# A change to a kernel

A Trainium2 kernel in Tile for eight cores. Each change is traced through the code before it is run; then its result is given, and at the end why.

## The inputs

From the reference program:

~~~python
D_MODEL = 1024
BATCH = 1
SEQ = 256
DEPTH = 1
MIX_WIDTH = D_MODEL
HEAD_DIM = 64
RWKV_WIDTH = MIX_WIDTH // 2
RWKV_HEADS = RWKV_WIDTH // HEAD_DIM
MOBA_WIDTH = MIX_WIDTH - RWKV_WIDTH
MOBA_HEADS = MOBA_WIDTH // HEAD_DIM
DECAY_LORA = 64
ICLR_LORA = 64
GATE_LORA = 128
DECAY_SCALE = math.exp(-0.5)
GN_EPS = 64e-5
MOBA_BLOCK = 256
MOBA_TOPK = 3
MOBA_Q_CHUNK = 32
MEM_LEN = 256
XATTN_HEADS = 4
XATTN_HEAD_DIM = D_MODEL // XATTN_HEADS
D_FF = 4 * D_MODEL
NORM_EPS = 1e-6
RWKV_IN = 3 * RWKV_WIDTH + DECAY_LORA + ICLR_LORA + GATE_LORA
MOBA_IN = 3 * MOBA_WIDTH
IN_WIDTH = RWKV_IN + MOBA_IN
kernel_name = "hymba_rwkv7_moba_xattn_sqrelu"
_drawn_inputs = setup_float32
def setup_float32(seed: int = 0) -> dict:
    key = jax.random.key(0)
    ks = jax.random.split(key, 26)
    L = DEPTH
    f32 = jnp.float32
    nrm = lambda k, shape, s: jax.random.normal(k, shape, f32) * s
    return {
        "x": nrm(ks[0], (BATCH, SEQ, D_MODEL), 1.0),
        "mem": nrm(ks[1], (BATCH, MEM_LEN, D_MODEL), 1.0),
        "norm_mix": 1.0 + nrm(ks[2], (L, D_MODEL), 0.02),
        "w_in": nrm(ks[3], (L, D_MODEL, IN_WIDTH), D_MODEL ** -0.5),
        "rwkv_mu": jax.random.uniform(ks[4], (L, RWKV_IN), f32),
        "rwkv_w0": jax.random.uniform(ks[5], (L, RWKV_WIDTH), f32, -3.0, 1.0),
        "rwkv_w_up": nrm(ks[6], (L, DECAY_LORA, RWKV_WIDTH), 0.1 * DECAY_LORA ** -0.5),
        "rwkv_a0": nrm(ks[7], (L, RWKV_WIDTH), 0.1),
        "rwkv_a_up": nrm(ks[8], (L, ICLR_LORA, RWKV_WIDTH), 0.1 * ICLR_LORA ** -0.5),
        "rwkv_g_up": nrm(ks[9], (L, GATE_LORA, RWKV_WIDTH), GATE_LORA ** -0.5),
        "rwkv_k_k": 0.85 + nrm(ks[10], (L, RWKV_WIDTH), 0.02),
        "rwkv_k_a": 1.0 + nrm(ks[11], (L, RWKV_WIDTH), 0.02),
        "rwkv_r_k": nrm(ks[12], (L, RWKV_HEADS, HEAD_DIM), 0.1),
        "rwkv_ln_w": 1.0 + nrm(ks[13], (L, RWKV_WIDTH), 0.02),
        "rwkv_ln_b": nrm(ks[14], (L, RWKV_WIDTH), 0.01),
        "w_mix_out": nrm(ks[15], (L, MIX_WIDTH, D_MODEL), MIX_WIDTH ** -0.5),
        "norm_xattn": 1.0 + nrm(ks[16], (L, D_MODEL), 0.02),
        "norm_mem": 1.0 + nrm(ks[17], (L, D_MODEL), 0.02),
        "w_xq": nrm(ks[18], (L, D_MODEL, D_MODEL), D_MODEL ** -0.5),
        "w_xkv": nrm(ks[19], (L, D_MODEL, 2 * D_MODEL), D_MODEL ** -0.5),
        "w_xo": nrm(ks[20], (L, D_MODEL, D_MODEL), D_MODEL ** -0.5),
        "norm_ffn": 1.0 + nrm(ks[21], (L, D_MODEL), 0.02),
        "w_ff1": nrm(ks[22], (L, D_MODEL, D_FF), D_MODEL ** -0.5),
        "w_ff2": nrm(ks[23], (L, D_FF, D_MODEL), D_FF ** -0.5),
        "norm_final": 1.0 + nrm(ks[24], (D_MODEL,), 0.02),
    }
def setup_float32(seed=0):
    import zlib
    import numpy as np
    out = dict(_drawn_inputs(seed))
    spreads = {}
    factors = {'norm_mix': 3.729,
     'rwkv_w_up': 8.0,
     'rwkv_a0': 3.055,
     'rwkv_a_up': 3.557,
     'rwkv_k_k': 200.0,
     'rwkv_k_a': 6.699,
     'rwkv_ln_w': 49.143,
     'rwkv_ln_b': 172.425,
     'norm_xattn': 8.0,
     'norm_mem': 8.0,
     'norm_ffn': 16.98,
     'norm_final': 23.547}
    for name, (base, spread) in spreads.items():
        noise = np.random.default_rng([zlib.crc32(name.encode()), seed]).standard_normal(out[name].shape)
        drawn = base * np.exp(spread * noise) if base else spread * noise
        out[name] = __import__('jax').numpy.asarray(drawn.astype(out[name].dtype))
    for name, factor in factors.items():
        out[name] = (out[name] * factor).astype(out[name].dtype)
    return out
def setup_inputs():
    return {k: jnp.asarray(v).astype(jnp.bfloat16) for k, v in setup_float32(0).items()}
~~~

## The kernel

This version passes the check below. Parts that the changes do not touch are left out, as marked.

~~~python
import math
import numpy as np
import ml_dtypes
from concourse import mybir, bass
BF = mybir.dt.bfloat16
F32 = mybir.dt.float32
ACT = mybir.ActivationFunctionType
ALU = mybir.AluOpType
AX = mybir.AxisListType
GROUPS = [list(range(8))]
EPS = 1e-6
GN_EPS = 64e-5
SDEC = 0.5 * math.exp(-0.5)
def input_shard_spec():
    a = ("core_a", "core_b", "hbm")
    return {
# ... lines 17 to 27 left out
        "w_xo": (None, ("core_a", "core_b"), None),
        "w_ff1": (None, None, a),
        "w_ff2": (None, a, None),
    }
def _consts():
# ... lines 33 to 40 left out
    obd = blk(64)
    late = [obd, 0.5 * lev(1), 0.5 * up.T, 0.5 * upi, up, upi] + [lev(l) + eye for l in range(2, 8)]
    late = np.concatenate(late, axis=1)
    t = i % 32
    g = (t[:, None] == t[None, :]).astype(np.float32)
    caus = np.where(i[None, :] <= i[:, None], 0.0, -1e30).astype(np.float32)
    r = np.arange(8)
    sel = (r[None, None, :] == 4 * r[None, :2, None] + (i // 32)[:, None, None]).astype(np.float32).reshape(128, 16)
    f = np.concatenate([g, caus, eye - obd / 64, sel], axis=1)
    bf = ml_dtypes.bfloat16
    return eye.astype(bf), eye, late.astype(bf), f
def kernel(tc, ins, outs):
    nc = tc.nc
    pid = nc.sync.partition_id()
    eye_np, eyef_np, late_np, f_np = _consts()
    c_eye = nc.inline_tensor(eye_np, name="ceye")
# ... lines 57 to 70 stand in the diff
        STT = nc.vector.scalar_tensor_tensor
        act = nc.scalar.activation
        w_in = ins["w_in"]
        mu = ins["rwkv_mu"]
        hd = pid // 2
        xt = S([128, 2, 1024], BF, "xt")
        ident = S([128, 128], BF, "ident")
        identf = S([128, 128], F32, "identf")
# ... lines 79 to 82 left out
        wh = {}
        def load_head(nm, base):
            wh[nm] = S([128, 8, 64], BF, "w_" + nm)
            nc.sync.dma_start(
                out=wh[nm][:],
                in_=w_in[0, :, bass.ds(pid * 64 + base, 64)].rearrange("(k p) n -> p k n", p=128))
        nc.sync.dma_start(out=xt[:, 0, :], in_=ins["x"][0, 0:128, :])
        nc.sync.dma_start(out=xt[:, 1, :], in_=ins["x"][0, 128:256, :])
        nc.scalar.dma_start(out=ident[:], in_=c_eye[:, :])
        nc.scalar.dma_start(out=nmix[:], in_=ins["norm_mix"][0].rearrange("(k p) -> k p", p=128))
        nc.scalar.dma_start(out=identf[:], in_=c_eyef[:, :])
        nc.sync.dma_start(
            out=prow[0:3, 0:64],
            in_=mu[0, 0:1536].rearrange("(a b) -> a b", b=512)[:, bass.ds(pid * 64, 64)])
# ... lines 97 to 104 left out
        gup = S([128, 64], BF, "gup")
        nmem = S([8, 128], BF, "nmem")
# ... lines 107 to 112 left out
        nhalf = S([128, 2], F32, "nhalf")
        nc.vector.memset(nhalf[:], -0.5)
        uT = S([128, 8, 257], BF, "uT")
# ... lines 116 to 120 left out
        rsf = S([128, 257], F32, "rsf")
# ... lines 122 to 126 left out
        nc.sync.dma_start(out=prow2[0:1, 0:64], in_=ins["rwkv_r_k"][0])
        for i, n in enumerate(("rwkv_ln_w", "rwkv_ln_b")):
            nc.sync.dma_start(out=prow2[1 + i:2 + i, 0:64], in_=ins[n][0:1, :])
        nc.sync.dma_start(out=nmem[:], in_=ins["norm_mem"][0].rearrange("(k p) -> k p", p=128))
# ... lines 131 to 137 left out
        gmat, caus, cbd = cf[:, 0:128], cf[:, 128:256], cf[:, 256:384]
        sel = cf[:, 384:400].rearrange("p (a r) -> p a r", r=8)
        obd, m_z1, m_lo, m_rb = late[:, 0, :], late[:, 1, :], late[:, 2, :], late[:, 3, :]
        m_k = late[:, 4:6, :]
        wmqk = S([128, 8, 2, 64], BF, "wmqk")
        wmv = S([128, 8, 64], BF, "wmv")
        for i in range(2):
            nc.sync.dma_start(
                out=wmqk[:, :, i, :],
                in_=w_in[0, :, bass.ds(pid * 64 + 1792 + 512 * i, 64)].rearrange("(k p) n -> p k n", p=128))
        nc.sync.dma_start(
            out=wmv[:], in_=w_in[0, :, bass.ds(pid * 64 + 2816, 64)].rearrange("(k p) n -> p k n", p=128))
        memt = S([128, 2, 1024], BF, "memt")
        nc.sync.dma_start(out=memt[:], in_=ins["mem"][0].rearrange("(b p) n -> p b n", p=128))
        wxq = S([128, 8, 256], BF, "wxq")
        nc.sync.dma_start(out=wxq[:], in_=ins["w_xq"][0].rearrange("(k p) n -> p k n", p=128))
        wmix = S([128, 8, 1024], BF, "wmix")
        for i in range(2):
# ... lines 156 to 161 stand in the diff
                out=xres[32 * j:32 * j + 32, :], in_=ins["x"][0, bass.ds(pid * 32, 32), 256 * j:256 * j + 256])
        gains = {}
        def load_gain(n):
            g = S([128, 256], BF, "g_" + n)
            src = ins[n][0] if n != "norm_final" else ins[n]
            for j in range(4):
                nc.sync.dma_start(
# ... lines 169 to 187 stand in the diff
            tc.add_manual_dep(
                d.ins, inst.ins.name,
                mybir.DependencyInfo(mybir.DependencyClass.Sync, mybir.DependencyReason.DATA), reason="dma order")
        def col(t, i):
            return t[:, i:i + 1]
# ... lines 193 to 195 left out
        def heat(n):
            pw = PX("pwarm")
            for _ in range(n):
                mm(pw[:, 0:256], lhsT=warm[:, 0:128], rhs=warm[:], start=True, stop=True)
        def powm(x, name, n):
            r = S([128, n], F32, name)
            nc.gpsimd.tensor_tensor(out=r[:], in0=x, in1=nhalf[:, 0:n], op=ALU.pow)
            return r
        heat(16)
        psn = PS("psn", BF)
        nc.tensor.transpose(psn[:, 0:8], nmix[:], ident[0:8, 0:8])
# ... lines 207 to 210 left out
        rsx = S([128, 2], F32, "rsx")
        for b in range(2):
            junk = S([128, 1024], BF, f"xjunk{b}")
            act(out=junk[:], in_=xt[:, b, :], func=ACT.Square, accum_out=ssx[:, b:b + 1])
        def x_rs(b):
            TS(out=msx[:, b:b + 1], in0=ssx[:, b:b + 1], scalar1=1.0 / 1024, scalar2=EPS, op0=ALU.mult, op1=ALU.add)
# ... lines 217 to 223 stand in the diff
            if k < 6:
                TS(out=uT[:, k, 1:257], in0=pt[:, 0:256], scalar1=col(gT, k), scalar2=None, op0=ALU.mult)
            else:
                act(out=uT[:, k, 1:257], in_=pt[:, 0:256], func=ACT.Copy, scale=col(gT, k))
# ... lines 228 to 230 left out
                x_rs(1)
        nc.gpsimd.tensor_copy(out=prow[0:9, 64:128], in_=prow[0:9, 0:64])
# ... lines 233 to 239 stand in the diff
                    mm(ps[64 * c:64 * c + 64, 0:129], lhsT=w[:, k, :], rhs=uT[:, k, 128 * c:128 * c + 129],
                       start=(k == 0), stop=(k == 7))
            return ps
        def mix_a(ps, n, rst, name):
            zs = S([128, n + 1], F32, "zs_" + name)
            TT(out=zs[:], in0=ps[:, 0:n + 1], in1=rst[:, 0:n + 1], op=ALU.mult)
            return zs
        def mix_b(zs, i, n, dt, name):
            t = S([128, n], F32, "mt_" + name)
            m = S([128, n], dt, "m_" + name)
            act(out=t[:], in_=zs[:, 1:n + 1], func=ACT.Copy, scale=col(OM, i))
            return t, m
        def mix_c(zs, tm, i, n):
            t, m = tm
            STT(out=m[:], in0=zs[:, 0:n], scalar=col(P, i), in1=t[:], op0=ALU.mult, op1=ALU.add)
            return m
        pz_k = zcp(wh["k"], "k")
        prs = PX("prs")
        for b in range(2):
            mm(prs[:, 128 * b:128 * b + 128], lhsT=rsx[:, b:b + 1].broadcast_to([128, 128]), rhs=identf[:],
               start=True, stop=True)
        psp_ = PX("pspar", BF)
        nc.tensor.transpose(psp_[:, 0:9], prow[:], ident[0:9, 0:9])
        P = S([128, 13], F32, "P")
# ... lines 264 to 267 left out
        nc.scalar.copy(out=rscp[0:64, 1:129], in_=prs[0:64, 0:128])
        nc.vector.tensor_copy(out=P[:, 0:9], in_=psp_[:, 0:9])
        nc.gpsimd.tensor_scalar(out=OM[:, 0:5], in0=P[:, 0:5], scalar1=-1.0, scalar2=1.0, op0=ALU.mult, op1=ALU.add)
        nc.gpsimd.tensor_scalar(out=HP[:, 5:9], in0=P[:, 5:9], scalar1=0.5, scalar2=None, op0=ALU.mult)
        nc.gpsimd.tensor_scalar(out=C0[:], in0=HP[:, 8:9], scalar1=-1.0, scalar2=1.0, op0=ALU.mult, op1=ALU.add)
        nc.scalar.copy(out=rsf[:, 1:257], in_=prs[:, 0:256])
        pz_wd = zcp(wl[:, :, 0:64], "wd")
        pz_ad = zcp(wl[:, :, 64:128], "ad")
# ... lines 276 to 278 left out
        mk = mix_c(zs_k, mtk, 1, 128)
        mtwd = mix_b(zs_wd, 3, 128, F32, "wd")
        zs_ad = mix_a(pz_ad, 128, rscp, "ad")
        sq = S([128, 128], BF, "sq")
# ... lines 283 to 295 stand in the diff
            x = S([128, 2], F32, name + "_x")
            TS(out=x[:], in0=p2[:, 0:2], scalar1=a, scalar2=b, op0=op0, op1=op1)
            return powm(x[:], name + "_r", 2)
# ... lines 299 to 306 stand in the diff
        twd = S([128, 128], BF, "twd")
        act(out=twd[:], in_=mwd[:], func=ACT.Tanh)
        mad = mix_c(zs_ad, mtad, 4, 128)
        psw = PS("psw")
        mm(psw[:, 0:128], lhsT=wupbd[:], rhs=twd[:], start=True, stop=True)
        psa = PS("psa")
        mm(psa[:, 0:128], lhsT=aupbd[:], rhs=mad[:], start=True, stop=True)
        th = S([128, 128], F32, "th")
        act(out=th[:], in_=psw[:, 0:128], func=ACT.Tanh, scale=0.5, bias=col(HP, 5))
        zs_r = mix_a(pz_r, 128, rscp, "r")
# ... lines 317 to 322 stand in the diff
        zs_v = mix_a(pz_v, 128, rscp, "v")
        mtr = mix_b(zs_r, 0, 128, F32, "r")
        nc.vector.tensor_tensor_scan(
            out=cs[:, 1:129], data0=ones[:], data1=th[:], initial=0.0, op0=ALU.add, op1=ALU.add)
        cb = S([128, 2], F32, "cb")
        TS(out=cb[:, 0:1], in0=cs[:, 64:65], scalar1=SDEC, scalar2=None, op0=ALU.mult)
        TS(out=cb[:, 1:2], in0=cs[:, 64:65], scalar1=-SDEC, scalar2=None, op0=ALU.mult)
# ... lines 330 to 332 left out
        act(out=EW[:], in_=cs[:], func=ACT.Exp, scale=-SDEC, bias=cb[:, 0:1])
        act(out=EWi[:], in_=cs[:, 1:129], func=ACT.Exp, scale=SDEC, bias=cb[:, 1:2])
        act(out=emid[:], in_=cs[:, 64:65], func=ACT.Exp, scale=-SDEC)
        kkn = S([128, 128], F32, "kkn")
        STT(out=kkn[:], in0=mk[:], scalar=col(P, 7), in1=inv[:, 0:128], op0=ALU.mult, op1=ALU.mult)
        b2 = S([128, 128], F32, "b2")
        STT(out=b2[:], in0=ta[:], scalar=1.0, in1=kkn[:], op0=ALU.add, op1=ALU.mult)
        ar = S([128, 2, 128], BF, "ar")
        STT(out=ar[:, 0, :], in0=kkn[:], scalar=-1.0, in1=EW[:, 0:128], op0=ALU.mult, op1=ALU.mult)
        be = S([128, 128], BF, "be")
        TT(out=be[:], in0=b2[:], in1=EWi[:], op=ALU.mult)
        ka = S([128, 128], F32, "ka")
        nc.gpsimd.tensor_scalar(out=ka[:], in0=ta[:], scalar1=col(HP, 8), scalar2=C0[:], op0=ALU.mult, op1=ALU.add)
        kp = S([128, 128], F32, "kp")
        nc.gpsimd.tensor_tensor(out=kp[:], in0=mk[:], in1=ka[:], op=ALU.mult)
        kap = S([128, 128], BF, "kap")
        nc.gpsimd.tensor_tensor(out=kap[:], in0=kp[:], in1=EWi[:], op=ALU.mult)
        mtv = mix_b(zs_v, 2, 128, F32, "v")
        mr = mix_c(zs_r, mtr, 0, 128)
        TT(out=ar[:, 1, :], in0=mr[:], in1=EW[:, 1:129], op=ALU.mult)
        Z1, M, RB, RA = [None] * 2, [None] * 2, [None] * 2, [None] * 2
        pas, pks, AKRK = [], [], []
        for c in range(2):
# ... lines 356 to 362 stand in the diff
            TT(out=z[:], in0=pas[c][:, 128:256], in1=m_z1, op=ALU.mult)
            Z1[c] = z
            m = S([128, 128], BF, f"m0_{c}")
            TT(out=m[:], in0=pas[c][:, 0:128], in1=m_lo, op=ALU.mult)
            M[c] = m
        mv = mix_c(zs_v, mtv, 2, 128)
        zs_gd = mix_a(pgd, 256, rsf, "gd")
        nc.gpsimd.tensor_copy(out=prow2[0:3, 64:128], in_=prow2[0:3, 0:64])
        psp2 = PS("pspar2", BF)
        nc.tensor.transpose(psp2[:, 0:4], prow2[:], ident[0:4, 0:4])
        nc.vector.tensor_copy(out=P[:, 9:13], in_=psp2[:, 0:4])
        nc.gpsimd.tensor_scalar(
# ... lines 375 to 388 stand in the diff
            k_ = S([128, 2, 128], BF, f"akrk_{c}")
# ... lines 390 to 396 stand in the diff
        glw = S([128, 128], F32, "glw")
# ... lines 398 to 403 stand in the diff
            for c in range(2):
                if l < 7:
                    pA = PS(f"pA{c}_{l}")
                    mm(pA[:, 0:128], lhsT=ident[:], rhs=ident[:], start=True, stop=False)
                    if l == 1:
                        mm(pA[:, 0:128], lhsT=M[c][:], rhs=ident[:], start=False, stop=False)
# ... lines 410 to 412 left out
                    nIZ[c] = S([128, 128], BF, f"iz{c}_{l + 1}")
                    TT(out=nIZ[c][:], in0=pA[:, 0:128], in1=late[:, 4 + l + 1, :], op=ALU.mult)
                if l < 6:
                    pB = PS(f"pB{c}_{l}")
                    if l == 1:
                        mm(pB[:, 0:128], lhsT=ident[:], rhs=M[c][:], start=True, stop=False)
# ... lines 419 to 421 left out
                    nM[c] = S([128, 128], BF, f"m{c}_{l}")
                    nc.scalar.copy(out=nM[c][:], in_=pB[:, 0:128])
            if l == 1:
                for c in range(2):
                    p0 = PS(f"pr{c}")
                    mm(p0[:, 0:64], lhsT=AKRK[c][:, 0, :], rhs=Vt[:, c, :], start=True, stop=True)
                    nc.scalar.copy(out=RA[c][:, 0:64], in_=p0[:, 0:64])
            for c in range(2):
                w = 64 * (c + 1)
                pC = PS(f"pC{c}_{l}")
                if l == 1:
                    mm(pC[:, 0:w], lhsT=ident[:], rhs=RA[c][:], start=True, stop=False)
# ... lines 434 to 436 left out
                nRA[c] = S([128, w], BF, f"ra{c}_{l}")
                if c == 0:
                    nc.vector.tensor_copy(out=nRA[c][:], in_=pC[:, 0:w])
# ... lines 440 to 452 stand in the diff
                nc.gpsimd.tensor_scalar(
                    out=bks[:, 1, :], in0=kap[:], scalar1=EW[:, 128:129], scalar2=None, op0=ALU.mult)
            if l == 5:
                pbk = PS("pbk", BF)
                for i in range(2):
# ... lines 458 to 463 stand in the diff
        ST = S([128, 64], BF, "ST")
        TS(out=ST[64:128, :], in0=pst[64:128, 0:64], scalar1=emid[64:128, :], scalar2=None, op0=ALU.mult)
        ph = PS("ph")
        mm(ph[64:128, 0:128], lhsT=RA[1][:, 64:128], rhs=RB[1][:], start=True, stop=True)
        HT = S([128, 128], BF, "HT")
        TT(out=HT[64:128, :], in0=ph[64:128, 0:128], in1=ar[64:128, 1, :], op=ALU.add)
        py = PS("py")
        mm(py[0:64, 0:128], lhsT=Vt[:, 0, :], rhs=AKRK[0][:, 1, :], start=True, stop=False)
        mm(py[0:64, 0:128], lhsT=RA[0][:], rhs=RB[0][:], start=False, stop=True)
# ... lines 473 to 651 stand in the diff
                yall[:], ysend[:].rearrange("p (s f) -> p s f", f=32),
                remote_sem=cc.sems[0], rearrange="R p S f -> S p R f")
            cc.wait_inc(cc.sems[0], inc, acquire=[yall[:]])
        def project(lhs, w, name):
            ps = PS("pj_" + name)
            for k in range(8):
                for j in range(4):
                    mm(ps[32 * j:32 * j + 32, 0:256], lhsT=lhs(k), rhs=w[:, k, 256 * j:256 * j + 256],
                       start=(k == 0), stop=(k == 7))
            return ps
        def mean_sq(h, name, out=None):
            junk = S([128, 256], BF, name + "_j")
            part = S([128, 1], F32, name + "_part")
            act(out=junk[:], in_=h[:], func=ACT.Square, accum_out=part[:])
            pt = PS(name + "_pt")
            mm(pt[:, 0:1], lhsT=gmat, rhs=part[:], start=True, stop=True)
            ms = None
            if out is None:
                ms = S([128, 1], F32, name + "_ms")
                out = ms[:]
            TS(out=out, in0=pt[:, 0:1], scalar1=1.0 / 1024, scalar2=EPS, op0=ALU.mult, op1=ALU.add)
            return ms
        def turned(src, name):
            pt = PS(name + "_ptr", BF)
            for hh in range(2):
                nc.tensor.transpose(pt[:, 128 * hh:128 * hh + 128], src[:, 128 * hh:128 * hh + 128], ident[:])
            return pt
        def turn(src, name, eng):
            pt = turned(src, name)
            o = S([128, 2, 4, 32], BF, name + "_T")
            nc.vector.tensor_copy(out=o[:], in_=pt[:, 0:256].rearrange("p (h j t) -> p h j t", h=2, j=4))
            return o
        def gained(h, n):
            o = S([128, 256], BF, "hg_" + n)
            TT(out=o[:], in0=h[:], in1=gains[n][:], op=ALU.mult)
# ... lines 687 to 699 stand in the diff
        hpay = S([128, 256], BF, "hpay")
        pht = turned(gained(h1, "norm_xattn"), "hT")
        ms1 = mean_sq(h1, "n1")
        nc.vector.tensor_copy(
            out=hpay[:, 0:256].rearrange("p (t j h) -> p h j t", j=4, h=2),
# ... lines 705 to 710 stand in the diff
            inc0 = cc.remote_dma_broadcast_einops(
                mall[:], ms1[:], remote_sem=cc.sems[0], repeat="R p f -> S p R f")
# ... lines 713 to 715 left out
            cc.wait_inc(cc.sems[1], inc, acquire=[hall[:]])
        msel = S([128, 2, 8], F32, "msel")
# ... lines 718 to 724 stand in the diff
        rst = powm(mst[:], "rst", 2)
        r16 = S([128, 2], F32, "r16")
# ... lines 727 to 730 left out
        for tt in range(2):
            psx = PS(f"psx{tt}")
            for k in range(8):
                mm(psx[:, 0:256], lhsT=hl(tt, k), rhs=QK[:, k, :], start=(k == 0), stop=(k == 7))
            xmx = S([128, 1], F32, f"xmx{tt}")
            nc.vector.tensor_reduce(out=xmx[:], in_=psx[:, 0:256], axis=AX.X, op=ALU.max, negate=True)
            nb = S([128, 1], F32, f"nb{tt}")
            TT(out=nb[:], in0=xmx[:], in1=r16[:, tt:tt + 1], op=ALU.mult)
            xe = S([128, 256], F32, f"xe{tt}")
            xsm = S([128, 1], F32, f"xsm{tt}")
            act(out=xe[:], in_=psx[:, 0:256], func=ACT.Exp, bias=nb[:], scale=r16[:, tt:tt + 1], accum_out=xsm[:])
            xri = S([128, 1], F32, f"xri{tt}")
            nc.vector.reciprocal(out=xri[:], in_=xsm[:])
            en = S([128, 256], BF, f"en{tt}")
            TS(out=en[:], in0=xe[:], scalar1=xri[:], scalar2=None, op0=ALU.mult)
            pe_ = turned(en, f"eT{tt}")
            nc.scalar.copy(out=eT[:, :, tt, :], in_=pe_[:, 0:256].rearrange("p (m t) -> p m t", m=2))
        xpart = S([128, 8, 128], BF, "xpart")
        for tt in range(2):
            pxo = PS(f"pxo{tt}")
            for s_ in range(4):
                for mb in range(2):
# ... lines 753 to 770 left out
        TT(out=h2[:], in0=pxs[:, 0:256], in1=h1[:], op=ALU.add)
# ... lines 772 to 774 left out
        nc.vector.reciprocal(out=rq2[:], in_=ms2[:])
# ... lines 776 to 834 left out
~~~

## The check

Each version is built for the chip and then run in the instruction-level simulator with its race detector on. The run must end, and the outputs must be finite and agree with the reference within bounds. A version can fail by a data race, a semaphore race, a deadlock, NaN or inf, wrong values, a read of memory that it has not written, or a refusal by the build. The simulator fills memory that was never written with NaN and refuses most reads of bytes that still belong to an earlier tile. Tile gives a tile its slot at its first write; tiles of one tag take their slots in the order in which the code first writes them, while other ready work may be reordered; a deadlock over slots is found when the kernel is built.

## Change 1, to the kernel above

~~~diff
--- before.py
+++ after.py
@@ -57,14 +57,16 @@
     c_eyef = nc.inline_tensor(eyef_np, name="ceyef")
     c_late = nc.inline_tensor(late_np, name="clate")
     c_f = nc.inline_tensor(f_np, name="cfp")
-    with tc.sbuf_pool(name="sb", bufs=1) as sb, tc.psum_pool(name="psp", bufs=6) as pp, \
-            tc.psum_pool(name="psq", bufs=2) as pq_:
+    with tc.sbuf_pool(name="sb", bufs=1) as sb, tc.psum_pool(name="psp", bufs=4) as pp, \
+            tc.psum_pool(name="psq", bufs=2) as pq_, tc.psum_pool(name="psm", bufs=2) as pm_:
         def S(shape, dt, name):
             return sb.tile(shape, dt, name=name)
         def PS(name, dt=F32):
             return pp.tile([128, 512 if dt == F32 else 1024], dt, name=name, tag="ps")
         def PX(name, dt=F32):
             return pq_.tile([128, 512 if dt == F32 else 1024], dt, name=name, tag="px")
+        def PM(name, dt=F32):
+            return pm_.tile([128, 512 if dt == F32 else 1024], dt, name=name, tag="pm")
         mm = nc.tensor.matmul
         TT = nc.vector.tensor_tensor
         TS = nc.vector.tensor_scalar
@@ -156,6 +158,22 @@
             nc.sync.dma_start(
                 out=wmix[64 * i:64 * i + 64, :, :],
                 in_=ins["w_mix_out"][0, 512 * i:512 * i + 512, :].rearrange("(r p) n -> p r n", p=64))
+        wxk = S([128, 8, 256], BF, "wxk")
+        wxv = S([128, 8, 256], BF, "wxv")
+        wxo = S([128, 2, 4, 128], BF, "wxo")
+        def load_kv(i, w):
+            return nc.sync.dma_start(
+                out=w[:],
+                in_=ins["w_xkv"][0, :, bass.ds(hd * 256 + 1024 * i, 256)].rearrange("(k p) n -> p k n", p=128))
+        def load_xo(d):
+            return nc.sync.dma_start(
+                out=wxo[:, d],
+                in_=ins["w_xo"][0, 128 * d:128 * d + 128, :].rearrange("p (j b c) -> p j (b c)", j=4, b=2)[
+                    :, :, bass.ds((pid % 2) * 128, 128)])
+        load_kv(0, wxk)
+        load_kv(1, wxv)
+        for d in range(2):
+            load_xo(d)
         xres = S([128, 256], BF, "xres")
         for j in range(4):
             nc.sync.dma_start(
@@ -169,19 +187,8 @@
                     out=g[32 * j:32 * j + 32, :], in_=src[256 * j:256 * j + 256].unsqueeze(0).broadcast_to([32, 256]))
             gains[n] = g
         load_gain("norm_xattn")
-        wxk = S([128, 8, 256], BF, "wxk")
-        wxv = S([128, 8, 256], BF, "wxv")
-        wxo = S([128, 2, 4, 128], BF, "wxo")
-        def load_kv(i, w):
-            return nc.sync.dma_start(
-                out=w[:],
-                in_=ins["w_xkv"][0, :, bass.ds(hd * 256 + 1024 * i, 256)].rearrange("(k p) n -> p k n", p=128))
-        def load_xo(d):
-            return nc.sync.dma_start(
-                out=wxo[:, d],
-                in_=ins["w_xo"][0, 128 * d:128 * d + 128, :].rearrange("p (j b c) -> p j (b c)", j=4, b=2)[
-                    :, :, bass.ds((pid % 2) * 128, 128)])
-        load_kv(0, wxk)
+        load_gain("norm_ffn")
+        load_gain("norm_final")
         wf1 = S([128, 8, 512], BF, "wf1")
         wf2 = S([128, 4, 1024], BF, "wf2")
         def after(d, inst):
@@ -217,7 +224,7 @@
             nc.gpsimd.tensor_tensor(out=rsx[:, b:b + 1], in0=msx[:, b:b + 1], in1=nhalf[:, 0:1], op=ALU.pow)
         pts = []
         for k in range(8):
-            pt = PS(f"x_pt{k}", BF) if k < 6 else PX(f"x_pt{k}", BF)
+            pt = (PS if k < 4 else PX if k < 6 else PM)(f"x_pt{k}", BF)
             pts.append(pt)
             for b in range(2):
                 nc.tensor.transpose(pt[:, 128 * b:128 * b + 128], xt[:, b, 128 * k:128 * k + 128], ident[:])
@@ -233,7 +240,7 @@
         nc.gpsimd.tensor_copy(out=wupbd[64:128, 64:128], in_=wupbd[0:64, 0:64])
         nc.gpsimd.tensor_copy(out=aupbd[64:128, 64:128], in_=aupbd[0:64, 0:64])
         heat(6)
-        def zcp(w, name):
+        def zcp(w, name, PS=PS):
             ps = PS("z_" + name)
             for k in range(8):
                 for c in range(2):
@@ -283,13 +290,13 @@
         act(out=sq[:], in_=mk[:], func=ACT.Square, scale=col(P, 7))
         mwd = mix_c(zs_wd, mtwd, 3, 128)
         mtad = mix_b(zs_ad, 4, 128, BF, "ad")
-        pz_r = zcp(wh["r"], "r")
-        pz_v = zcp(wh["v"], "v")
+        pz_r = zcp(wh["r"], "r", PM)
         pgd = PX("psgd")
         def gd_mm(ks):
             for k in ks:
                 mm(pgd[:, 0:257], lhsT=wl[:, k, 128:256], rhs=uT[:, k, :], start=(k == 0), stop=(k == 7))
         gd_mm(range(0, 4))
+        G = {}
         def spread2_a(src, name, a, b, op0, op1):
             p2 = PS(name + "_p2")
             mm(p2[:, 0:2], lhsT=src, rhs=obd[:, 0:128:64], start=True, stop=True)
@@ -299,8 +306,8 @@
         def spread2_b(r, name):
             pb = PS(name + "_pb")
             for c in range(2):
-                mm(pb[64 * c:64 * c + 64, 0:128], lhsT=r[:, c:c + 1].broadcast_to([128, 64]), rhs=identf[:],
-                   start=True, stop=True)
+                G["last"] = mm(pb[64 * c:64 * c + 64, 0:128], lhsT=r[:, c:c + 1].broadcast_to([128, 64]),
+                               rhs=identf[:], start=True, stop=True)
             return pb
         rkk = spread2_a(sq[:], "kk", 1e-24, 1.0, ALU.max, ALU.mult)
         gd_mm(range(4, 8))
@@ -317,6 +324,7 @@
         ta = S([128, 128], F32, "ta")
         act(out=ta[:], in_=psa[:, 0:128], func=ACT.Tanh, scale=0.5, bias=col(HP, 6))
         inv = spread2_b(rkk, "kk")
+        pz_v = zcp(wh["v"], "v", PM)
         pqk = PX("pqk")
         for k in range(8):
             mm(pqk[:, 0:256], lhsT=wmqk[:, k, :, :], rhs=uT[:, k, 1:257], start=(k == 0), stop=(k == 7))
@@ -356,7 +364,7 @@
             s = slice(64 * c, 64 * c + 64)
             pa = PS(f"pa{c}")
             mm(pa[:, 128:256], lhsT=be[s, :], rhs=ar[s, 0, :], start=True, stop=True)
-            mm(pa[:, 0:128], lhsT=ar[s, 0, :], rhs=be[s, :], start=True, stop=True)
+            i_pa = mm(pa[:, 0:128], lhsT=ar[s, 0, :], rhs=be[s, :], start=True, stop=True)
             pas.append(pa)
         for c in range(2):
             z = S([128, 128], BF, f"z1_{c}")
@@ -375,14 +383,14 @@
             out=OM[:, 12:13], in0=P[:, 12:13], scalar1=-1.0, scalar2=1.0, op0=ALU.mult, op1=ALU.add)
         mtgd = mix_b(zs_gd, 12, 256, F32, "gd")
         sched.__exit__(None, None, None)
-        psv = PS("psv")
+        psv = PX("psv")
         mm(psv[:, 0:128], lhsT=mv[:], rhs=cbd, start=True, stop=True)
         Vt = S([128, 2, 64], BF, "Vt")
-        nc.scalar.copy(out=Vt[:], in_=psv[:, 0:128].rearrange("p (a b) -> p a b", b=64))
+        i_vt = nc.scalar.copy(out=Vt[:], in_=psv[:, 0:128].rearrange("p (a b) -> p a b", b=64))
         pqb = []
         for c in range(2):
             s = slice(64 * c, 64 * c + 64)
-            pk = PS(f"pk{c}")
+            pk = PM(f"pk{c}")
             mm(pk[:, 0:256], lhsT=kap[s, :], rhs=ar[s, :, :], start=True, stop=True)
             mm(pk[:, 256:384], lhsT=be[s, :], rhs=ar[s, 1, :], start=True, stop=True)
             pks.append(pk)
@@ -390,7 +398,7 @@
             TT(out=k_[:, 0, :], in0=pk[:, 0:128], in1=m_k[:, 0, :], op=ALU.mult)
             AKRK.append(k_)
             RA[c] = S([128, 64 * (c + 1)], BF, f"rai_{c}")
-        pat = PS("pat", BF)
+        pat = PX("pat", BF)
         nc.tensor.transpose(pat[:, 0:128], ar[:, 0, :], ident[:])
         nc.scalar.copy(out=RA[1][:, 64:128], in_=pat[:, 64:128])
         gg = S([128, 128], F32, "gg")
@@ -398,6 +406,164 @@
         bg = S([128, 128], F32, "bg")
         bv = S([128, 128], F32, "bv")
         ysend = S([128, 256], BF, "ysend")
+        side = []
+        def add(fn):
+            side.append(fn)
+        def run(n=1):
+            for _ in range(n):
+                if side:
+                    side.pop(0)()
+        @add
+        def _():
+            G["bon"] = S([128, 128], BF, "bon")
+            nc.gpsimd.tensor_scalar(out=kp[:], in0=kp[:], scalar1=col(P, 9), scalar2=None, op0=ALU.mult)
+            nc.gpsimd.tensor_tensor(out=G["bon"][:], in0=mr[:], in1=kp[:], op=ALU.mult)
+        @add
+        def _():
+            mgd = mix_c(zs_gd, mtgd, 12, 256)
+            tg = S([128, 256], F32, "tg")
+            act(out=tg[:], in_=mgd[:], func=ACT.Tanh, scale=0.5)
+            G["sg"] = S([128, 256], BF, "sg")
+            nc.gpsimd.tensor_scalar(out=G["sg"][:], in0=tg[:], scalar1=0.5, scalar2=0.5, op0=ALU.mult, op1=ALU.add)
+        mq = S([64, 256], BF, "mq")
+        mkk = S([64, 256], BF, "mkk")
+        mvt = S([128, 2, 64], BF, "mvt")
+        @add
+        def _():
+            TT(out=mq[:], in0=pqk[0:64, 0:256], in1=rsf[0:64, 1:257], op=ALU.mult)
+        @add
+        def _():
+            G["pmv"] = PX("pmv")
+            for b in range(2):
+                for k in range(8):
+                    mm(G["pmv"][:, 64 * b:64 * b + 64], lhsT=uT[:, k, 1 + 128 * b:129 + 128 * b], rhs=wmv[:, k, :],
+                       start=(k == 0), stop=(k == 7))
+            TT(out=mkk[:], in0=pqk[64:128, 0:256], in1=rsf[64:128, 1:257], op=ALU.mult)
+        @add
+        def _():
+            for b in range(2):
+                act(out=mvt[:, b, :], in_=G["pmv"][:, 64 * b:64 * b + 64], func=ACT.Copy, scale=col(rsx, b))
+            G["pg"] = PX("psg")
+            for c in range(2):
+                mm(G["pg"][64 * c:64 * c + 64, 0:128], lhsT=gup[:], rhs=G["sg"][:, 128 * c:128 * c + 128],
+                   start=True, stop=True)
+            mm(G["pg"][:, 128:256], lhsT=obd, rhs=G["bon"][:], start=True, stop=True)
+        @add
+        def _():
+            act(out=glw[:], in_=G["pg"][:, 0:128], func=ACT.Copy, scale=col(P, 10))
+            nc.scalar.copy(out=gg[:], in_=G["pg"][:, 0:128])
+            TT(out=bv[:], in0=G["pg"][:, 128:256], in1=mv[:], op=ALU.mult)
+            nc.gpsimd.tensor_scalar(out=bv[:], in0=bv[:], scalar1=col(P, 11), scalar2=None, op0=ALU.add)
+            nc.gpsimd.tensor_tensor(out=bg[:], in0=bv[:], in1=gg[:], op=ALU.mult)
+        A = [dict(), dict()]
+        def att1(b):
+            w = 128 * (b + 1)
+            A[b]["ps"] = pss = PX(f"pss{b}")
+            mm(pss[:, 0:w], lhsT=mq[:, 128 * b:128 * b + 128], rhs=mkk[:, 0:w], start=True, stop=True)
+        def att2(b):
+            w = 128 * (b + 1)
+            pss = A[b]["ps"]
+            A[b]["sc"] = sc = S([128, w], F32, f"sc{b}")
+            TT(out=sc[:, w - 128:w], in0=pss[:, w - 128:w], in1=caus, op=ALU.add)
+            if b:
+                nc.scalar.copy(out=sc[:, 0:128], in_=pss[:, 0:128])
+            mx = S([128, 1], F32, f"mx{b}")
+            nc.vector.tensor_reduce(out=mx[:], in_=sc[:], axis=AX.X, op=ALU.max, negate=True)
+            A[b]["mx"] = mx8 = S([128, 1], F32, f"mx8{b}")
+            nc.gpsimd.tensor_scalar(out=mx8[:], in0=mx[:], scalar1=0.125, scalar2=None, op0=ALU.mult)
+        def att3(b):
+            w = 128 * (b + 1)
+            A[b]["pe"] = pe = S([128, w], F32, f"pe{b}")
+            A[b]["sm"] = sm = S([128, 1], F32, f"sm{b}")
+            act(out=pe[:], in_=A[b]["sc"][:], func=ACT.Exp, bias=A[b]["mx"][:], scale=0.125, accum_out=sm[:])
+            ri = S([128, 1], F32, f"ri{b}")
+            nc.vector.reciprocal(out=ri[:], in_=sm[:])
+            A[b]["pn"] = pn = S([128, w], BF, f"pn{b}")
+            TS(out=pn[:], in0=pe[:], scalar1=ri[:], scalar2=None, op0=ALU.mult)
+        def att4(b):
+            w = 128 * (b + 1)
+            ppt = PX(f"ppt{b}", BF)
+            for i in range(b + 1):
+                nc.tensor.transpose(ppt[:, 128 * i:128 * i + 128], A[b]["pn"][:, 128 * i:128 * i + 128], ident[:])
+            A[b]["pT"] = pT = S([128, w], BF, f"pT{b}")
+            nc.scalar.copy(out=pT[:], in_=ppt[:, 0:w])
+        def att5(b):
+            po = PX(f"po{b}")
+            for i in range(b + 1):
+                mm(po[64:128, 0:128], lhsT=mvt[:, i, :], rhs=A[b]["pT"][:, 128 * i:128 * i + 128],
+                   start=(i == 0), stop=(i == b))
+            nc.scalar.copy(out=ysend[64:128, 128 * b:128 * b + 128], in_=po[64:128, 0:128])
+        gM = S([128, 8], F32, "gM")
+        mT = S([128, 8, 256], BF, "mT")
+        wqT = S([128, 2, 8, 128], BF, "wqT")
+        rsmf = S([128, 256], F32, "rsmf")
+        QK = S([128, 8, 256], BF, "QK")
+        VO = S([128, 2, 512], BF, "VO")
+        KV = {"K": S([128, 2, 256], BF, "KT"), "V": S([128, 2, 256], BF, "VT")}
+        rsm = S([128, 2], F32, "rsm")
+        ssm = S([128, 2], F32, "ssm")
+        def mem_g():
+            pmn = PM("pmn", BF)
+            nc.tensor.transpose(pmn[:, 0:8], nmem[:], ident[0:8, 0:8])
+            nc.vector.tensor_copy(out=gM[:], in_=pmn[:, 0:8])
+        def mem_sq(b):
+            junk = S([128, 1024], BF, f"mjunk{b}")
+            act(out=junk[:], in_=memt[:, b, :], func=ACT.Square, accum_out=ssm[:, b:b + 1])
+            if b:
+                ms = S([128, 2], F32, "msm")
+                nc.gpsimd.tensor_scalar(
+                    out=ms[:], in0=ssm[:], scalar1=1.0 / 1024, scalar2=EPS, op0=ALU.mult, op1=ALU.add)
+                nc.gpsimd.tensor_tensor(out=rsm[:], in0=ms[:], in1=nhalf[:], op=ALU.pow)
+        def mem_t(k):
+            pt = PM(f"m_pt{k}", BF)
+            for b in range(2):
+                nc.tensor.transpose(pt[:, 128 * b:128 * b + 128], memt[:, b, 128 * k:128 * k + 128], ident[:])
+            if k % 2:
+                act(out=mT[:, k, :], in_=pt[:, 0:256], func=ACT.Copy, scale=col(gM, k))
+            else:
+                TS(out=mT[:, k, :], in0=pt[:, 0:256], scalar1=col(gM, k), scalar2=None, op0=ALU.mult)
+        def mem_rs():
+            pms = PM("pms")
+            for b in range(2):
+                mm(pms[:, 128 * b:128 * b + 128], lhsT=rsm[:, b:b + 1].broadcast_to([128, 128]), rhs=identf[:],
+                   start=True, stop=True)
+            nc.scalar.copy(out=rsmf[:], in_=pms[:, 0:256])
+        def wq_t(d):
+            pt = PM(f"wq_pt{d}", BF)
+            for k in range(8):
+                nc.tensor.transpose(pt[:, 128 * k:128 * k + 128], wxq[:, k, 128 * d:128 * d + 128], ident[:])
+            nc.vector.tensor_copy(out=wqT[:, d, 0:4, :], in_=pt[:, 0:512].rearrange("p (k f) -> p k f", k=4))
+            nc.scalar.copy(out=wqT[:, d, 4:8, :], in_=pt[:, 512:1024].rearrange("p (k f) -> p k f", k=4))
+        def kv_p(nm, d):
+            w = wxk if nm == "K" else wxv
+            pk_ = PM(f"p{nm}{d}")
+            for k in range(8):
+                mm(pk_[:, 0:256], lhsT=w[:, k, 128 * d:128 * d + 128], rhs=mT[:, k, :], start=(k == 0), stop=(k == 7))
+            TT(out=KV[nm][:, d, :], in0=pk_[:, 0:256], in1=rsmf[:], op=ALU.mult)
+        def qk_p(k2):
+            pa_ = PM(f"pQK{k2}")
+            for q in range(2):
+                for d in range(2):
+                    mm(pa_[:, 256 * q:256 * q + 256], lhsT=wqT[:, d, 2 * k2 + q, :], rhs=KV["K"][:, d, :],
+                       start=(d == 0), stop=(d == 1))
+            e = nc.scalar.copy if k2 % 2 else nc.vector.tensor_copy
+            e(out=QK[:, 2 * k2:2 * k2 + 2, :], in_=pa_[:].rearrange("p (q m) -> p q m", q=2))
+        def vo_p(mb):
+            pv_ = PM(f"pVO{mb}")
+            for d in range(2):
+                mm(pv_[:], lhsT=KV["V"][:, d, 128 * mb:128 * mb + 128], rhs=wxo[:, d].rearrange("p j c -> p (j c)"),
+                   start=(d == 0), stop=(d == 1))
+            e = nc.scalar.copy if mb else nc.vector.tensor_copy
+            e(out=VO[:, mb, :], in_=pv_[:])
+        memside = [mem_g] + [lambda k=k: mem_t(k) for k in range(8)]
+        memside += [lambda b=b: mem_sq(b) for b in range(2)]
+        memside += [lambda: wq_t(0), lambda: wq_t(1), mem_rs, lambda: kv_p("K", 0), lambda: kv_p("K", 1)]
+        memside += [lambda k=k: qk_p(k) for k in range(4)]
+        valside = [lambda: kv_p("V", 0), lambda: kv_p("V", 1), lambda: vo_p(0), lambda: vo_p(1)]
+        PLAN = {1: [lambda: run(2)], 2: [lambda: run(1), lambda: att1(1), lambda: att1(0)],
+                3: [lambda: run(1), lambda: att2(1)], 4: [lambda: run(1), lambda: att2(0), lambda: att3(1)],
+                5: [lambda: run(1), lambda: att3(0)], 6: [lambda: run(9), lambda: att4(1)],
+                7: [lambda: att4(0), lambda: att5(1), lambda: att5(0)]}
         IZ = [None] * 2
         for l in range(1, 8):
             nIZ, nM, nRA = [None] * 2, [None] * 2, [None] * 2
@@ -440,13 +606,12 @@
                 else:
                     nc.scalar.copy(out=nRA[c][:], in_=pC[:, 0:w])
             IZ, M, RA = nIZ, nM, nRA
-            if l in (2, 3):
-                c = l - 2
-                rb = S([128, 128], BF, f"rb_{c}")
-                TT(out=rb[:], in0=pks[c][:, 256:384], in1=m_rb, op=ALU.mult)
-                RB[c] = rb
-                TT(out=AKRK[c][:, 1, :], in0=pks[c][:, 128:256], in1=m_k[:, 1, :], op=ALU.mult)
             if l == 1:
+                for c in range(2):
+                    rb = S([128, 128], BF, f"rb_{c}")
+                    TT(out=rb[:], in0=pks[c][:, 256:384], in1=m_rb, op=ALU.mult)
+                    RB[c] = rb
+                    TT(out=AKRK[c][:, 1, :], in0=pks[c][:, 128:256], in1=m_k[:, 1, :], op=ALU.mult)
                 bks = S([128, 2, 128], BF, "bks")
                 nc.gpsimd.tensor_scalar(
                     out=bks[:, 0, :], in0=be[:], scalar1=EW[:, 128:129], scalar2=0.5, op0=ALU.mult, op1=ALU.mult)
@@ -458,6 +623,8 @@
                     nc.tensor.transpose(pbk[:, 128 * i:128 * i + 128], bks[:, i, :], ident[:])
                 bkt = S([128, 2, 64], BF, "bkt")
                 nc.scalar.copy(out=bkt[:], in_=pbk[:, 0:256].rearrange("p (a b) -> p a b", b=128)[:, :, 0:64])
+            for f in PLAN[l]:
+                f()
         pst = PS("pst")
         mm(pst[64:128, 0:64], lhsT=bkt[:, 1, :], rhs=Vt[:, 0, :], start=True, stop=False)
         mm(pst[64:128, 0:64], lhsT=bkt[:, 0, :], rhs=RA[0][:], start=False, stop=True)
@@ -473,179 +640,21 @@
         mm(py[64:128, 0:128], lhsT=Vt[:, 1, :], rhs=AKRK[1][:, 1, :], start=True, stop=False)
         mm(py[64:128, 0:128], lhsT=RA[1][:, 0:64], rhs=RB[1][:], start=False, stop=False)
         mm(py[64:128, 0:128], lhsT=ST[64:128, :], rhs=HT[64:128, :], start=False, stop=True)
-        side = []
-        def add(fn):
-            side.append(fn)
-        def run(n=1):
-            for _ in range(n):
-                if side:
-                    side.pop(0)()
-        G = {}
-        @add
-        def _():
-            G["bon"] = S([128, 128], BF, "bon")
-            nc.gpsimd.tensor_scalar(out=kp[:], in0=kp[:], scalar1=col(P, 9), scalar2=None, op0=ALU.mult)
-            nc.gpsimd.tensor_tensor(out=G["bon"][:], in0=mr[:], in1=kp[:], op=ALU.mult)
-        @add
-        def _():
-            mgd = mix_c(zs_gd, mtgd, 12, 256)
-            tg = S([128, 256], F32, "tg")
-            act(out=tg[:], in_=mgd[:], func=ACT.Tanh, scale=0.5)
-            G["sg"] = S([128, 256], BF, "sg")
-            nc.gpsimd.tensor_scalar(out=G["sg"][:], in0=tg[:], scalar1=0.5, scalar2=0.5, op0=ALU.mult, op1=ALU.add)
-        mq = S([64, 256], BF, "mq")
-        mkk = S([64, 256], BF, "mkk")
-        mvt = S([128, 2, 64], BF, "mvt")
-        @add
-        def _():
-            TT(out=mq[:], in0=pqk[0:64, 0:256], in1=rsf[0:64, 1:257], op=ALU.mult)
-        @add
-        def _():
-            G["pmv"] = PX("pmv")
-            for b in range(2):
-                for k in range(8):
-                    mm(G["pmv"][:, 64 * b:64 * b + 64], lhsT=uT[:, k, 1 + 128 * b:129 + 128 * b], rhs=wmv[:, k, :],
-                       start=(k == 0), stop=(k == 7))
-            TT(out=mkk[:], in0=pqk[64:128, 0:256], in1=rsf[64:128, 1:257], op=ALU.mult)
-        @add
-        def _():
-            for b in range(2):
-                act(out=mvt[:, b, :], in_=G["pmv"][:, 64 * b:64 * b + 64], func=ACT.Copy, scale=col(rsx, b))
-            G["pg"] = PX("psg")
-            for c in range(2):
-                mm(G["pg"][64 * c:64 * c + 64, 0:128], lhsT=gup[:], rhs=G["sg"][:, 128 * c:128 * c + 128],
-                   start=True, stop=True)
-            mm(G["pg"][:, 128:256], lhsT=obd, rhs=G["bon"][:], start=True, stop=True)
-        @add
-        def _():
-            act(out=glw[:], in_=G["pg"][:, 0:128], func=ACT.Copy, scale=col(P, 10))
-            nc.scalar.copy(out=gg[:], in_=G["pg"][:, 0:128])
-            TT(out=bv[:], in0=G["pg"][:, 128:256], in1=mv[:], op=ALU.mult)
-            nc.gpsimd.tensor_scalar(out=bv[:], in0=bv[:], scalar1=col(P, 11), scalar2=None, op0=ALU.add)
-            nc.gpsimd.tensor_tensor(out=bg[:], in0=bv[:], in1=gg[:], op=ALU.mult)
-        run(20)
         ysq = S([128, 128], BF, "ysq")
         act(out=ysq[:], in_=py[:, 0:128], func=ACT.Square)
         yg = S([128, 128], F32, "yg")
         TT(out=yg[:], in0=py[:, 0:128], in1=glw[:], op=ALU.mult)
         rgn = spread2_a(ysq[:], "gn", 1.0 / 64, GN_EPS, ALU.mult, ALU.add)
         yrs = spread2_b(rgn, "gn")
+        i_gn = G["last"]
         yn = S([128, 128], F32, "yn")
         TT(out=yn[:], in0=yg[:], in1=yrs[:, 0:128], op=ALU.mult)
         for c in range(2):
             s = slice(64 * c, 64 * c + 64)
             TT(out=ysend[0:64, 128 * c:128 * c + 128], in0=yn[s, :], in1=bg[s, :], op=ALU.add)
-        A = [dict(), dict()]
-        def att1(b):
-            w = 128 * (b + 1)
-            A[b]["ps"] = pss = PX(f"pss{b}")
-            mm(pss[:, 0:w], lhsT=mq[:, 128 * b:128 * b + 128], rhs=mkk[:, 0:w], start=True, stop=True)
-        def att2(b):
-            w = 128 * (b + 1)
-            pss = A[b]["ps"]
-            A[b]["sc"] = sc = S([128, w], F32, f"sc{b}")
-            TT(out=sc[:, w - 128:w], in0=pss[:, w - 128:w], in1=caus, op=ALU.add)
-            if b:
-                nc.scalar.copy(out=sc[:, 0:128], in_=pss[:, 0:128])
-            mx = S([128, 1], F32, f"mx{b}")
-            nc.vector.tensor_reduce(out=mx[:], in_=sc[:], axis=AX.X, op=ALU.max, negate=True)
-            A[b]["mx"] = mx8 = S([128, 1], F32, f"mx8{b}")
-            nc.gpsimd.tensor_scalar(out=mx8[:], in0=mx[:], scalar1=0.125, scalar2=None, op0=ALU.mult)
-        def att3(b):
-            w = 128 * (b + 1)
-            A[b]["pe"] = pe = S([128, w], F32, f"pe{b}")
-            A[b]["sm"] = sm = S([128, 1], F32, f"sm{b}")
-            act(out=pe[:], in_=A[b]["sc"][:], func=ACT.Exp, bias=A[b]["mx"][:], scale=0.125, accum_out=sm[:])
-            ri = S([128, 1], F32, f"ri{b}")
-            nc.vector.reciprocal(out=ri[:], in_=sm[:])
-            A[b]["pn"] = pn = S([128, w], BF, f"pn{b}")
-            nc.gpsimd.tensor_scalar(out=pn[:], in0=pe[:], scalar1=ri[:], scalar2=None, op0=ALU.mult)
-        def att4(b):
-            w = 128 * (b + 1)
-            ppt = PX(f"ppt{b}", BF)
-            for i in range(b + 1):
-                nc.tensor.transpose(ppt[:, 128 * i:128 * i + 128], A[b]["pn"][:, 128 * i:128 * i + 128], ident[:])
-            A[b]["pT"] = pT = S([128, w], BF, f"pT{b}")
-            nc.scalar.copy(out=pT[:], in_=ppt[:, 0:w])
-        def att5(b):
-            po = PX(f"po{b}")
-            for i in range(b + 1):
-                mm(po[64:128, 0:128], lhsT=mvt[:, i, :], rhs=A[b]["pT"][:, 128 * i:128 * i + 128],
-                   start=(i == 0), stop=(i == b))
-            nc.scalar.copy(out=ysend[64:128, 128 * b:128 * b + 128], in_=po[64:128, 0:128])
-        for f, b in ((att1, 0), (att2, 0), (att3, 0), (att1, 1), (att2, 1), (att3, 1), (att4, 0), (att5, 0), (att4, 1),
-                     (att5, 1)):
-            side.append(lambda f=f, b=b: f(b))
-        gM = S([128, 8], F32, "gM")
-        mT = S([128, 8, 256], BF, "mT")
-        wqT = S([128, 2, 8, 128], BF, "wqT")
-        rsmf = S([128, 256], F32, "rsmf")
-        QK = S([128, 8, 256], BF, "QK")
-        VO = S([128, 2, 512], BF, "VO")
-        KV = {"K": S([128, 2, 256], BF, "KT"), "V": S([128, 2, 256], BF, "VT")}
-        rsm = S([128, 2], F32, "rsm")
-        ssm = S([128, 2], F32, "ssm")
-        def mem_g():
-            pmn = PX("pmn", BF)
-            nc.tensor.transpose(pmn[:, 0:8], nmem[:], ident[0:8, 0:8])
-            nc.vector.tensor_copy(out=gM[:], in_=pmn[:, 0:8])
-        def mem_sq(b):
-            junk = S([128, 1024], BF, f"mjunk{b}")
-            act(out=junk[:], in_=memt[:, b, :], func=ACT.Square, accum_out=ssm[:, b:b + 1])
-            if b:
-                ms = S([128, 2], F32, "msm")
-                nc.gpsimd.tensor_scalar(
-                    out=ms[:], in0=ssm[:], scalar1=1.0 / 1024, scalar2=EPS, op0=ALU.mult, op1=ALU.add)
-                nc.gpsimd.tensor_tensor(out=rsm[:], in0=ms[:], in1=nhalf[:], op=ALU.pow)
-        def mem_t(k):
-            pt = PX(f"m_pt{k}", BF)
-            for b in range(2):
-                nc.tensor.transpose(pt[:, 128 * b:128 * b + 128], memt[:, b, 128 * k:128 * k + 128], ident[:])
-            if k % 2:
-                act(out=mT[:, k, :], in_=pt[:, 0:256], func=ACT.Copy, scale=col(gM, k))
-            else:
-                TS(out=mT[:, k, :], in0=pt[:, 0:256], scalar1=col(gM, k), scalar2=None, op0=ALU.mult)
-        def mem_rs():
-            pms = PX("pms")
-            for b in range(2):
-                mm(pms[:, 128 * b:128 * b + 128], lhsT=rsm[:, b:b + 1].broadcast_to([128, 128]), rhs=identf[:],
-                   start=True, stop=True)
-            nc.scalar.copy(out=rsmf[:], in_=pms[:, 0:256])
-        def wq_t(d):
-            pt = PX(f"wq_pt{d}", BF)
-            for k in range(8):
-                nc.tensor.transpose(pt[:, 128 * k:128 * k + 128], wxq[:, k, 128 * d:128 * d + 128], ident[:])
-            nc.vector.tensor_copy(out=wqT[:, d, 0:4, :], in_=pt[:, 0:512].rearrange("p (k f) -> p k f", k=4))
-            nc.scalar.copy(out=wqT[:, d, 4:8, :], in_=pt[:, 512:1024].rearrange("p (k f) -> p k f", k=4))
-        def kv_p(nm, d):
-            w = wxk if nm == "K" else wxv
-            pk_ = PX(f"p{nm}{d}")
-            for k in range(8):
-                mm(pk_[:, 0:256], lhsT=w[:, k, 128 * d:128 * d + 128], rhs=mT[:, k, :], start=(k == 0), stop=(k == 7))
-            TT(out=KV[nm][:, d, :], in0=pk_[:, 0:256], in1=rsmf[:], op=ALU.mult)
-        def qk_p(k2):
-            pa_ = PX(f"pQK{k2}")
-            for q in range(2):
-                for d in range(2):
-                    mm(pa_[:, 256 * q:256 * q + 256], lhsT=wqT[:, d, 2 * k2 + q, :], rhs=KV["K"][:, d, :],
-                       start=(d == 0), stop=(d == 1))
-            e = nc.scalar.copy if k2 % 2 else nc.vector.tensor_copy
-            e(out=QK[:, 2 * k2:2 * k2 + 2, :], in_=pa_[:].rearrange("p (q m) -> p q m", q=2))
-        def vo_p(mb):
-            pv_ = PX(f"pVO{mb}")
-            for d in range(2):
-                mm(pv_[:], lhsT=KV["V"][:, d, 128 * mb:128 * mb + 128], rhs=wxo[:, d].rearrange("p j c -> p (j c)"),
-                   start=(d == 0), stop=(d == 1))
-            e = nc.scalar.copy if mb else nc.vector.tensor_copy
-            e(out=VO[:, mb, :], in_=pv_[:])
-        memside = [mem_g] + [lambda k=k: mem_t(k) for k in range(8)]
-        memside += [lambda b=b: mem_sq(b) for b in range(2)]
-        memside += [lambda: wq_t(0), lambda: wq_t(1), mem_rs, lambda: kv_p("K", 0), lambda: kv_p("K", 1)]
-        memside += [lambda k=k: qk_p(k) for k in range(4)]
-        valside = [lambda: kv_p("V", 0), lambda: kv_p("V", 1), lambda: vo_p(0), lambda: vo_p(1)]
-        run(20)
-        for f in memside[:-6]:
-            f()
+        with tc.issue_after(i_pa.ins), tc.issue_after(i_vt.ins):
+            for f in memside[:-6]:
+                f()
         yall = S([128, 8, 32], BF, "yall")
         with tc.collective(replica_groups=GROUPS, shared_outs=[yall[:]], sems=1) as cc:
             inc = cc.remote_dma_broadcast_einops(
@@ -687,13 +696,7 @@
             return o
         flag = S([128, 2], BF, "flag")
         i_y = nc.gpsimd.tensor_copy(out=flag[:, 0:1], in_=yall[:, 0, 0:1])
-        after(load_kv(1, wxv), i_y)
-        for d in range(2):
-            after(load_xo(d), i_y)
-        load_gain("norm_ffn")
-        load_gain("norm_final")
-        for f in memside[-6:]:
-            f()
+        after(nc.sync.dma_start(out=wf1[:], in_=ins["w_ff1"][0].rearrange("(k p) n -> p k n", p=128)), i_y)
         pm = project(lambda k: yall[:, k, :], wmix, "mix")
         h1 = S([128, 256], F32, "h1")
         TT(out=h1[:], in0=pm[:, 0:256], in1=xres[:], op=ALU.add)
@@ -705,6 +708,9 @@
             in_=pht[:, 0:256].rearrange("p (h j t) -> p h j t", h=2, j=4))
         for f in valside:
             f()
+        with tc.issue_after(i_gn.ins):
+            for f in memside[-6:]:
+                f()
         hall = S([128, 8, 256], BF, "hall")
         mall = S([128, 8, 1], F32, "mall")
         with tc.collective(replica_groups=GROUPS, shared_outs=[hall[:], mall[:]], sems=2) as cc:
@@ -718,7 +724,6 @@
         i_h = nc.gpsimd.tensor_tensor(
             out=msel[:], in0=mall[:].rearrange("p r o -> p o r").broadcast_to([128, 2, 8]),
             in1=sel, op=ALU.mult)
-        after(nc.sync.dma_start(out=wf1[:], in_=ins["w_ff1"][0].rearrange("(k p) n -> p k n", p=128)), i_h)
         after(nc.sync.dma_start(out=wf2[:], in_=ins["w_ff2"][0].rearrange("(k p) n -> p k n", p=128)), i_h)
         mst = S([128, 2], F32, "mst")
         nc.vector.tensor_reduce(out=mst[:], in_=msel[:], axis=AX.X, op=ALU.add)
~~~

### Trace

1. Hunks in order.
- Pools: `psp` 6→4 bufs (tag `ps`), `psq` stays 2 (tag `px`), new `psm` 2 (tag `pm`), helper `PM`.
- Loads of `wxk`, `wxv`, `wxo` move up, without `after`.
- `load_gain` for `norm_ffn`, `norm_final` moves up.
- `x_pt0..3` on `ps`, `x_pt4,5` on `px`, `x_pt6,7` on `pm`.
- `zcp` takes a pool argument.
- `pz_r` on `pm`; `pz_v` removed here; dict `G` created.
- `G["last"]` records a matmul.
- `pz_v` on `pm`, after `inv`.
- `i_pa` names a matmul.
- `psv` to `px`; `i_vt` named; `pk0,1` to `pm`.
- `pat` to `px`.
- Side, attention and memory helpers are defined before the level loop; memory tiles on `pm`; `pn` on VectorE; `PLAN`.
- `rb` and `AKRK[c][:, 1, :]` move to l=1.
- `PLAN[l]` runs after each level.
- Old block removed; `i_gn`; `memside[:-6]` under `issue_after`.
- `wf1` load after `i_y`; `memside[-6:]` removed there.
- `memside[-6:]` placed after `valside`.
- Old `wf1` load removed.

2. Banks. Each tile is 512 fp32 or 1024 bf16, 2 KiB. 4+2+2 = 8 banks, the count per partition in the Trainium skill, "PSUM — Partial Sum Buffer". Same total as 6+2; it fits.

3. Moved loads. `wxk`, `wxv`, `wxo`, the gains and `wf1` are each written by their own DMA ahead of their readers in code order. `after` is defined before its use with `i_y`. The removed `after(..., i_y)` edges ordered DMA traffic only; no data passed along them. `G` exists before `spread2_b` first runs.

4. `ps` with four slots, early part. Order: `psn`, `x_pt0..3`. `x_pt3` is the fifth and needs `psn`'s slot; the reader that fills `gT` is left out, between lines 207 and 210, ahead of the transposes in code. Each `x_pt` is read in its own trip. Then `z_k`, `z_wd`, `z_ad`, `kk_p2`, `psw`, `psa`, `kk_pb`, `pa0`, `pa1`. `kk_p2` is read at once by `TS`; `psw` by `th`, `psa` by `ta`. `pa0` needs `kk_p2`'s or `psw`'s slot, both released by earlier reads. `inv` is read by `kkn` before `pa0`. No tile waits on a later one.

5. `ps` in the loop. At l=1: `pA0_1`, `pB0_1`, `pA1_1`, `pB1_1`, `pr0`, `pr1`, `pC0_1`, `pC1_1`. Can `pr0` get a slot? `pA0_1` is read by the `TT` into `nIZ[0]`, which needs only `pA` and `late`. `pas` were read into `Z1`, `M` earlier. Middle trip l=5: six tiles plus `pbk`, each evacuated by the next line. l=7: only `pC`. Afterwards `pst`, `ph`, `py`, `gn_p2`, `gn_pb`: `pst` is released by the `ST` scale, so `gn_pb` as fifth finds a slot.

6. `pm` order: `x_pt6`, `x_pt7`, `z_r`, `z_v`, `pk0`, `pk1`, `pmn`, `m_pt0..7`, `wq_pt0,1`, `pms`, `pV0,1`, `pVO0,1`, `pK0,1`, `pQK0..3`. `pk0` needs `z_r` released by `zs_r = mix_a(pz_r...)`, `pk1` needs `z_v` released by `zs_v`; both precede. `pmn` needs `pk0` released: its last reads, `rb` and `AKRK[c][:, 1, :]`, now sit at l=1 and depend only on `pk` and `late`. The rest are evacuated inside their helper. `memside` has 1+8+2+5+4 = 20 entries; `[:-6]` ends with `mem_rs`, so `rsmf` and `mT` are written before `kv_p("V", 0)` reads them. `[-6:]` writes `KV["K"]` then `QK`, ahead of `psx`. The `issue_after` edges point back to earlier instructions on the same engine.

7. `px` before the loop: `pwarm`, `x_pt4`, `x_pt5`, `prs`, `pspar`, `pwarm` (`heat(6)` precedes `prs` in code, read by nothing), `psgd`, `pqk`, `psv`, `pat`. `pqk` is first read by side entry 3 (`mq`) and last by entry 4 (`mkk`), inside the loop. So `pqk` holds one slot, and `psv`, `pat` share the other. `psv` needs `psgd` released: `zs_gd = mix_a(pgd, ...)` precedes it. `pat` needs `psv` released by the `i_vt` copy, which precedes it. One slot is enough up to here.

8. `PLAN` by hand. `side` has six entries: bon, sg, mq, pmv+mkk, mvt+psg, glw. l=1: `run(2)` pops bon, sg. l=2: mq, then `att1(1)`, `att1(0)`. l=3: pmv+mkk, `att2(1)`. l=4: mvt+psg, `att2(0)`, `att3(1)`. l=5: glw, `att3(0)`. l=6: `run(9)` finds `side` empty; `att4(1)`. l=7: `att4(0)`, `att5(1)`, `att5(0)`.

9. Who writes `mkk` before `att1` reads it? The read: `mm(pss[:, 0:w], lhsT=mq[...], rhs=mkk[:, 0:w])` at l=2, w=256 then 128. The only write: `TT(out=mkk[:], in0=pqk[64:128, 0:256], ...)` in entry 4, traced at l=3. In the passing code `run(20)` emptied `side` before any `att1`. Now both matmuls read `mkk` one level before it is written. The write is then ordered after those reads, not before. If run, this is a read of unwritten SBUF. Since Tile gives a slot at first write, `mkk` also has no slot at that read; how the builder treats that, the Trainium skill does not say.

10. Does the schedule get that far? `px` slots at l=2: slot A holds `pqk`, not yet released because the `mkk` line still reads it. Slot B, free after the `pat` copy, goes to `pss1`. `pss0` is next in tag order and needs a slot. `pqk` is released only after the `mkk` `TT`; that `TT` writes `mkk`, which the earlier `pss0` matmul reads, so it follows that matmul. Slot A cannot free. `pss1` is released after `att2(1)`, whose reads need `pss1`, `caus` and nothing from `pss0`. So `pss0` can take slot B once `att2(1)` is pulled ahead, which the scheduler may do with ready work.

11. Continuing: `pss0` in B, then the `mkk` `TT` runs, `pqk` frees, `pmv` takes A. `psg` needs `pss0` (freed by `att2(0)`) or `pmv` (freed by the `mvt` copies just before it). `ppt1`, `ppt0`, `po1`, `po0` are each evacuated in their helper. With that reordering no slot cycle is certain. In strict code order `pss0` would block, but Tile reorders other ready work, so a deadlock is only possible.

12. Operands. `TS(out=pn, in0=pe, scalar1=ri)` is all SBUF, as in `en`. The in-place `kp` scaling follows the `kap` line that reads `kp`; Tile orders that pair. `glw`, `bg` are written at l=5, ahead of `yg` and `ysend[0:64]`. `mvt` is written at l=4, read at l=7. All legal.

13. Weighing. The read of `mkk` by `att1(1)` at l=2 ahead of its writer at l=3 stands in code order and holds on every schedule. The `px` pressure of step 10 resolves through `att2(1)`, so a build deadlock ranks second. A builder refusal of a read of a tile without a slot is a further possibility that the printed lines do not decide. The version is expected to fail at the `pss1` matmul on never-written `mkk`.

Verdict before the run: it reads memory that it has not written, or goes out of bounds (chance of passing: 2 in 100).

### Result

The version read memory that it had not written, or went out of bounds.

~~~text
concourse.bass_interp.WorkerFailure: Worker process crashed during simulation: 1 (exit code 1), 2 (exit code 1), 3 (exit code 1), 4 (exit code 1), 5 (exit code 1), 6 (exit code 1), 7 (exit code 1), 8 (exit code 1)
Worker 1 raised RuntimeError: Attempt to read data for sbuf tensor mkk_528 (id: 103) accessed memory that's uninitialized
(The other workers' errors are in this exception's `raised`, and on stderr.)
~~~

## Trying a fix

Step 9 found it: `mkk_528` is the `mkk` that `att1(1)` reads at l=2, before entry 4 writes it at l=3. Writing it beside `mq` cures both `att1` reads and releases `pqk`; `att2(1)` then goes first at l=3, releasing `pss1` for `pmv`.

~~~diff
--- before.py
+++ after.py
@@ -432,4 +432,5 @@
         def _():
             TT(out=mq[:], in0=pqk[0:64, 0:256], in1=rsf[0:64, 1:257], op=ALU.mult)
+            TT(out=mkk[:], in0=pqk[64:128, 0:256], in1=rsf[64:128, 1:257], op=ALU.mult)
         @add
         def _():
@@ -439,5 +440,4 @@
                     mm(G["pmv"][:, 64 * b:64 * b + 64], lhsT=uT[:, k, 1 + 128 * b:129 + 128 * b], rhs=wmv[:, k, :],
                        start=(k == 0), stop=(k == 7))
-            TT(out=mkk[:], in0=pqk[64:128, 0:256], in1=rsf[64:128, 1:257], op=ALU.mult)
         @add
         def _():
@@ -562,5 +562,5 @@
         valside = [lambda: kv_p("V", 0), lambda: kv_p("V", 1), lambda: vo_p(0), lambda: vo_p(1)]
         PLAN = {1: [lambda: run(2)], 2: [lambda: run(1), lambda: att1(1), lambda: att1(0)],
-                3: [lambda: run(1), lambda: att2(1)], 4: [lambda: run(1), lambda: att2(0), lambda: att3(1)],
+                3: [lambda: att2(1), lambda: run(1)], 4: [lambda: run(1), lambda: att2(0), lambda: att3(1)],
                 5: [lambda: run(1), lambda: att3(0)], 6: [lambda: run(9), lambda: att4(1)],
                 7: [lambda: att4(0), lambda: att5(1), lambda: att5(0)]}
~~~

Both halves of `pqk` are read at l=2 before either `att1`, so `mkk` is written and the slot is free. The two `px` slots then serve `pss1`, `pss0`, `pmv`, `psg`, `ppt1`, `ppt0`, `po1`, `po0` in code order, each after an earlier release. No tile is added. The remaining risk is a fault hidden behind the first, in the four `ps` slots, the `issue_after` edges or the left-out lines; it weighs moderately. Chance of passing: 80 in 100.

The patched version passed the check.

The pass confirms the moved `mkk` write together with the l=3 swap; the patched version was not run on a chip. The write now precedes both readers, which cures the fault. The swap was not tested alone; its need is not shown, since other ready work may be reordered. It traces the `pmv` matmuls after `att2(1)` and gives up the change's order there. No other early read of this kind shows in the printed lines.

## Why change 1 failed

The rule comes from the code order: a read traced ahead of a tile's only write gets no dependency on it, whatever order the scheduler then chooses. In the kernel before the change, `run(20)` emptied `side` before the attention steps were appended, so both operands of the `pss` matmuls were written first.

A chip would be harmed too (not run): by the code, the scores would be formed from whatever bytes SBUF held, and they reach `ysend[64:128]`.

The trace in hindsight. Steps 8 and 9 decided it. One order in step 7 is false, against its own parenthesis: its `px` order lists "`prs`, `pspar`, `pwarm`", while `heat(6)` stands before `prs`, so the order is `pwarm`, `x_pt4`, `x_pt5`, `pwarm`, `prs`, `pspar`. The result settles both doubts: the build accepted the early read, and the slot pressure of step 10 gave no deadlock. The patched version takes that pressure away: `pqk` is last read before `pss1` is written, and `att2(1)` stands before `pmv`. The `ps` order of steps 4 and 5 leaves out `pspar2`, which is written after `pa1` and read by the copy right after its transpose. Step 4 rested on left-out lines for the reader of `psn`, step 5 on left-out matmuls of `pA`, `pB` and `pC`, step 10 on a guess about reordering.

To carry over. When deferred closures are popped by count from a list and interleaved with their consumers, add up the pops level by level and confirm that the entry writing each tile is traced before the first call that reads it.
